# A change to a kernel

A Trainium2 kernel in Tile for eight cores. Each change is traced through the code before it is run; then its result is given, and at the end why.

## The inputs

From the reference program:

~~~python
D_MODEL = 2048
BATCH = 1
SEQ = 256
DEPTH = 1
ATTN_WIDTH = D_MODEL // 2
CONV_WIDTH = D_MODEL - ATTN_WIDTH
HEAD_DIM = 128
N_HEADS = ATTN_WIDTH // HEAD_DIM
IN_COLS = 3 * ATTN_WIDTH + 2 * CONV_WIDTH
BLOCK = 256
TOP_BLOCKS = 3
Q_CHUNK = 16
CONV_K = 31
N_BUCKETS = 32
MAX_DISTANCE = 128
N_GROUPS = 4
EXPERTS_PER_GROUP = 8
N_EXPERTS = N_GROUPS * EXPERTS_PER_GROUP
EXPERT_TOP_K = 2
D_EXPERT = 256
PLE_DIM = 256
ALPHA = (2 * DEPTH) ** 0.25
BETA = (8 * DEPTH) ** -0.25
LN_EPS = 1e-5
kernel_name = "hymba_moba_conformer_hmoe_deepnorm"
_drawn_inputs = setup_float32
def setup_float32(seed: int = 0) -> dict:
    key = jax.random.key(0)
    ks = jax.random.split(key, 24)
    f32 = jnp.float32
    nrm = lambda k, shape, s: jax.random.normal(k, shape, f32) * s
    return {
        "x": nrm(ks[0], (BATCH, SEQ, D_MODEL), 1.0),
        "p": nrm(ks[1], (DEPTH, BATCH, SEQ, PLE_DIM), 1.0),
        "w_in": nrm(ks[2], (DEPTH, D_MODEL, IN_COLS), D_MODEL ** -0.5),
        "conv_w": nrm(ks[3], (DEPTH, CONV_K, CONV_WIDTH), CONV_K ** -0.5),
        "conv_b": nrm(ks[4], (DEPTH, CONV_WIDTH), 0.02),
        "conv_ln_g": 1.0 + nrm(ks[5], (DEPTH, CONV_WIDTH), 0.02),
        "conv_ln_b": nrm(ks[6], (DEPTH, CONV_WIDTH), 0.02),
        "w_out": nrm(ks[7], (DEPTH, ATTN_WIDTH + CONV_WIDTH, D_MODEL), BETA * D_MODEL ** -0.5),
        "rel_bias": nrm(ks[8], (N_BUCKETS, N_HEADS), 0.5),
        "ln1_g": 1.0 + nrm(ks[9], (DEPTH, D_MODEL), 0.02),
        "ln1_b": nrm(ks[10], (DEPTH, D_MODEL), 0.02),
        "router_g_w": nrm(ks[11], (DEPTH, D_MODEL, N_GROUPS), D_MODEL ** -0.5),
        "router_g_b": nrm(ks[12], (DEPTH, N_GROUPS), 0.01),
        "router_e_w": nrm(ks[13], (DEPTH, D_MODEL, N_EXPERTS), D_MODEL ** -0.5),
        "router_e_b": nrm(ks[14], (DEPTH, N_EXPERTS), 0.01),
        "expert_w_gu": nrm(ks[15], (DEPTH, N_EXPERTS, D_MODEL, 2 * D_EXPERT), D_MODEL ** -0.5),
        "expert_w_down": nrm(ks[16], (DEPTH, N_EXPERTS, D_EXPERT, D_MODEL), BETA * D_EXPERT ** -0.5),
        "ln2_g": 1.0 + nrm(ks[17], (DEPTH, D_MODEL), 0.02),
        "ln2_b": nrm(ks[18], (DEPTH, D_MODEL), 0.02),
        "ple_w": nrm(ks[19], (DEPTH, PLE_DIM, D_MODEL), 0.5 * PLE_DIM ** -0.5),
        "ple_gate_w": nrm(ks[20], (DEPTH, D_MODEL, D_MODEL), D_MODEL ** -0.5),
    }
def setup_float32(seed=0):
    import zlib
    import numpy as np
    out = dict(_drawn_inputs(seed))
    spreads = {}
    factors = {'conv_b': 3.532,
     'conv_ln_g': 6.003,
     'conv_ln_b': 5.896,
     'router_g_b': 6.491,
     'router_e_b': 5.383,
     'ln2_g': 2.909,
     'ln2_b': 2.928}
    for name, (base, spread) in spreads.items():
        noise = np.random.default_rng([zlib.crc32(name.encode()), seed]).standard_normal(out[name].shape)
        drawn = base * np.exp(spread * noise) if base else spread * noise
        out[name] = __import__('jax').numpy.asarray(drawn.astype(out[name].dtype))
    for name, factor in factors.items():
        out[name] = (out[name] * factor).astype(out[name].dtype)
    return out
def setup_inputs():
    return {k: jnp.asarray(v).astype(jnp.bfloat16) for k, v in setup_float32(0).items()}
~~~

## The kernel

This version passes the check below.

~~~python
import math
import numpy as np
from concourse import mybir
import concourse.bass as bass
from concourse.libnrt import logical_to_physical_core_id, CoreAddress
from concourse.replica_groups import get_dma_mask_from_physical
BF = mybir.dt.bfloat16
F32 = mybir.dt.float32
I32 = mybir.dt.int32
ALU = mybir.AluOpType
ACT = mybir.ActivationFunctionType
AX = mybir.AxisListType.X
MESH = ("core_a", "core_b", "hbm")
GROUPS = [list(range(8))]
ALPHA = 2.0 ** 0.25
EPS = 1e-5
NEG = -1e30
CAP = 64
def input_shard_spec():
    return {
        "conv_w": (None, None, MESH),
        "conv_b": (None, MESH),
        "conv_ln_g": (None, MESH),
        "conv_ln_b": (None, MESH),
        "rel_bias": (None, MESH),
        "expert_w_gu": (None, MESH, None, None),
        "expert_w_down": (None, MESH, None, None),
        "ple_w": (None, None, MESH),
        "ple_gate_w": (None, None, MESH),
    }
def _route(arm, rank):
    base = arm.logical - arm.logical % 8
    me = logical_to_physical_core_id(base + arm.logical % 8, arm.node_id_4)
    to = logical_to_physical_core_id(base + rank, arm.node_id_4)
    peer = CoreAddress.from_physical(to)
    return dict(pid=peer.pnc, routing_id=peer.rid, dma_engine_mask=get_dma_mask_from_physical(me, to))
def _engines_in(arm, rank):
    base = arm.logical - arm.logical % 8
    to = logical_to_physical_core_id(base + rank, arm.node_id_4)
    return sum(get_dma_mask_from_physical(logical_to_physical_core_id(base + r, arm.node_id_4), to).bit_count() for r in range(8) if r != rank)
def _bucket_onehot():
    n_b, max_d = 32, 128
    x = np.arange(384)
    r = 255 - x
    n = np.maximum(r, 0)
    half = n_b // 2
    nf = np.maximum(n, half).astype(np.float32)
    large = half + (np.log(nf / np.float32(half)) / np.float32(math.log(max_d / half)) * np.float32(n_b - half)).astype(np.int32)
    large = np.minimum(large, n_b - 1)
    b = np.where(n < half, n, large)
    oh = np.zeros((33, 384), np.float32)
    for i in range(384):
        if r[i] >= 0:
            oh[b[i], i] = 1.0
        else:
            oh[32, i] = 1.0
    return oh
def kernel(tc, ins, outs):
    nc = tc.nc
    V, S, T, G = nc.vector, nc.scalar, nc.tensor, nc.gpsimd
    onehot_dram = nc.inline_tensor(_bucket_onehot(), name="bucket_onehot")
    sync_dep = mybir.DependencyInfo(mybir.DependencyClass.Sync, mybir.DependencyReason.DATA)
    def send(cc, k, out, in_, **pattern):
        inc = cc.remote_dma_broadcast_einops(out, in_, remote_sem=cc.sems[k], **pattern)
        cc.wait_inc(cc.sems[k], inc, acquire=[out])
    with (
        tc.sbuf_pool(name="w", bufs=1) as wp,
        tc.sbuf_pool(name="c", bufs=1) as cp,
        tc.sbuf_pool(name="a", bufs=1) as ap,
        tc.sbuf_pool(name="t", bufs=4) as tp_,
        tc.sbuf_pool(name="b", bufs=6) as bp,
        tc.psum_pool(name="ps_mm", bufs=4) as pmm,
        tc.psum_pool(name="ps_sm", bufs=1) as psm,
        tc.psum_pool(name="ps_wm", bufs=1) as pwm,
        tc.psum_pool(name="ps_tp", bufs=2) as ptp,
    ):
        pid = nc.sync.partition_id()
        half_v = nc.vector.partition_id() & 1
        half_s = nc.scalar.partition_id() & 1
        mean_last = []
        def last_trigger():
            return [i for i in nc.cur_bb.bb.instructions if isinstance(i, mybir.InstRemoteDMABroadcastHostgenTriggerAnt)][-1]
        def rstd_of(sums, nm, m=1.0, r=None, behind=None):
            mean = ap.tile([128, 2], F32, name=nm + "_m")
            V.tensor_scalar(mean[:], sums[:, 0:2], 1.0 / m, None, op0=ALU.mult)
            v = ap.tile([128, 2], F32, name=nm + "_v")
            V.tensor_scalar(v[:], sums[:, 2:4], 1.0 / m, EPS, op0=ALU.mult, op1=ALU.add)
            for i in range(2):
                V.scalar_tensor_tensor(v[:, i:i + 1], mean[:, i:i + 1], mean[:, i:i + 1], v[:, i:i + 1], op0=ALU.mult, op1=ALU.subtract)
            last = V.tensor_scalar(v[:], v[:], -1.0, EPS, op0=ALU.mult, op1=ALU.max)
            r = ap.tile([128, 2], F32, name=nm + "_r") if r is None else r
            if behind is None:
                G.tensor_tensor(r[:, 0:2], v[:], nhalf[:], op=ALU.pow)
            else:
                with tc.issue_after(behind):
                    G.tensor_tensor(r[:, 0:2], v[:], nhalf[:], op=ALU.pow)
            mean_last.append(last)
            return mean, r
        wsrc = cp.tile([128, 128], BF, name="wsrc")
        V.memset(wsrc[:], 0.0)
        wps_ = pwm.tile([128, 512], F32, name="wm")
        def keep_clock(n, after=None, w=512):
            if after is None:
                for _ in range(n):
                    T.matmul(wps_[:, 0:w], wsrc[:], wsrc[:].unsqueeze(1).broadcast_to([128, w // 128, 128]), start=True, stop=True)
            else:
                with tc.issue_after(after.ins):
                    for _ in range(n):
                        T.matmul(wps_[:, 0:w], wsrc[:], wsrc[:].unsqueeze(1).broadcast_to([128, w // 128, 128]), start=True, stop=True)
        keep_clock(9)
        warm_act = cp.tile([1, 1], F32, name="warm_act")
        V.memset(warm_act[:], 0.0)
        S.activation(warm_act[:], warm_act[:], ACT.Tanh)
        diag = bp.tile([128, 31, 128], BF, name="diag", tag="big")
        xx = bp.tile([128, 2, 2048], BF, name="xx", tag="big")
        x = xx[:, 0, :].rearrange("p (i f) -> p i f", i=2)
        xT = xx[:, 1, :].rearrange("p (k t) -> p k t", k=8)
        paced = []
        def stream(out, in_, depth=4):
            d = nc.sync.dma_start(out=out, in_=in_)
            if len(paced) >= depth:
                tc.add_manual_dep(d.ins, paced[-depth].ins.name, sync_dep, reason="pace the weight stream")
            paced.append(d)
            return d
        def after(d, op):
            tc.add_manual_dep(d.ins, op.ins.name, sync_dep, reason="the exchange goes first")
        later = []
        cwt = cp.tile([31, 128], BF, name="cwt")
        S.dma_start(out=cwt[:], in_=ins["conv_w"][0])
        gu0 = wp.tile([128, 16, 512], BF, name="wgu0", tag="wgu0")
        S.dma_start(out=gu0[:, 0:2, :], in_=ins["expert_w_gu"][0, 0].rearrange("(k p) c -> p k c", p=128)[:, 0:2, :])
        relb = cp.tile([33, 1], BF, name="relb")
        V.memset(relb[:], NEG)
        S.dma_start(out=relb[0:32, :], in_=ins["rel_bias"][:, :])
        oh_f = tp_.tile([33, 384], F32, name="oh_f", tag="t2k")
        S.dma_start(out=oh_f[:], in_=onehot_dram[:])
        cbr = cp.tile([1, 128], BF, name="cbr")
        S.dma_start(out=cbr[:], in_=ins["conv_b"][:, :])
        for i in range(2):
            nc.sync.dma_start(out=x[:, i, :], in_=ins["x"][0, i * 128:(i + 1) * 128, bass.ds((pid & 1) * 1024, 1024)])
        wi = wp.tile([128, 5, 8, 256], BF, name="wi", tag="wdn")
        for j in (4, 3, 0, 1, 2):
            src = ins["w_in"][0, bass.ds((pid & 1) * 1024, 1024), bass.ds((pid & 6) * 128 + j * 1024, 256)].rearrange("(k p) c -> p k c", p=128)
            for kh in range(2):
                stream(wi[:, j, kh * 4:kh * 4 + 4], src[:, kh * 4:kh * 4 + 4])
        wo = wp.tile([128, 2, 2048], BF, name="wo", tag="wo")
        for r in (0, 1):
            for hh in range(2):
                d = stream(wo[:, r, hh * 1024:(hh + 1) * 1024], ins["w_out"][0, bass.ds(pid * 128 + r * 1024, 128), hh * 1024:(hh + 1) * 1024])
                if r == 0 and hh == 0:
                    wo_first = d
        cgb = cp.tile([1, 2, 128], BF, name="cgb")
        later.append(nc.sync.dma_start(out=cgb[:, 0, :], in_=ins["conv_ln_g"][:, :]))
        later.append(nc.sync.dma_start(out=cgb[:, 1, :], in_=ins["conv_ln_b"][:, :]))
        xown = ap.tile([128, 2, 256], BF, name="xown", tag="xown")
        for i in range(2):
            later.append(nc.sync.dma_start(
                out=xown[:, i, :],
                in_=ins["x"][0, bass.ds(pid * 16 + i * 128, 16), :].rearrange("a (q n) -> q a n", q=8),
            ))
        gu0_src = ins["expert_w_gu"][0, 0].rearrange("(k p) c -> p k c", p=128)
        def gu0_piece(k):
            stream(gu0[:, k * 2:(k + 1) * 2, :], gu0_src[:, k * 2:(k + 1) * 2, :])
        lnr = cp.tile([8, 4, 256], BF, name="lnr")
        for n, nm in enumerate(("ln1_g", "ln1_b")):
            later.append(nc.sync.dma_start(out=lnr[:, n, :], in_=ins[nm][0].rearrange("(q n) -> q n", q=8)))
        gu0_piece(1)
        wrg = cp.tile([128, 8, 8], BF, name="wrg")
        later.append(nc.sync.dma_start(out=wrg[:], in_=ins["router_g_w"][0].rearrange("(q f h) e -> f q (h e)", q=8, h=2)))
        wre = cp.tile([128, 8, 64], BF, name="wre")
        later.append(nc.sync.dma_start(out=wre[:], in_=ins["router_e_w"][0].rearrange("(q f h) e -> f q (h e)", q=8, h=2)))
        gu0_piece(2)
        pt_in = ap.tile([128, 2, 256], BF, name="pt_in")
        later.append(nc.sync.dma_start(out=pt_in[:], in_=ins["p"][0, 0].rearrange("(i p) f -> p i f", p=128)))
        rb = cp.tile([32, 36], BF, name="rb")
        gst = ap.tile([32, 128], BF, name="gst")
        small = [
            (rb[:, 0:4], ins["router_g_b"][0].partition_broadcast(32)),
            (rb[:, 4:36], ins["router_e_b"][0].partition_broadcast(32)),
            (lnr[:, 2, :], ins["ln2_g"][0].rearrange("(q n) -> q n", q=8)),
            (lnr[:, 3, :], ins["ln2_b"][0].rearrange("(q n) -> q n", q=8)),
            (gst[0:16, :], ins["ln2_g"][0].rearrange("(k p) -> k p", p=128)),
            (gst[16:32, :], ins["ln2_b"][0].rearrange("(k p) -> k p", p=128)),
        ]
        def load_small():
            if small:
                dst, src = small.pop(0)
                later.append(nc.sync.dma_start(out=dst, in_=src))
        gu0_piece(3)
        load_small()
        load_small()
        for k in range(4, 8):
            gu0_piece(k)
            if k > 4:
                load_small()
        wgu = [gu0]
        def load_gu(j):
            g = wp.tile([128, 16, 512], BF, name=f"wgu{j}", tag=f"wgu{j}")
            src = ins["expert_w_gu"][0, j].rearrange("(k p) c -> p k c", p=128)
            for k in range(8):
                if j == 2 and k == 4:
                    for kk in range(2):
                        stream(g[:, k * 2 + kk, :], src[:, k * 2 + kk, :])
                    continue
                if j == 1 and k == 5:
                    load_wple()
                stream(g[:, k * 2:(k + 1) * 2, :], src[:, k * 2:(k + 1) * 2, :])
                load_small()
            wgu.append(g)
        wple = wp.tile([128, 2, 256], BF, name="wple")
        mid = []
        def load_wple():
            mid.append(nc.sync.dma_start(out=wple[:], in_=ins["ple_w"][0].rearrange("(k p) c -> p k c", p=128)))
        for j in range(1, 3):
            load_gu(j)
        idb = cp.tile([128, 128], BF, name="idb")
        G.memset(idb[:], 1.0)
        G.affine_select(out=idb[:], in_=idb[:], pattern=[[-1, 128]], compare_op=ALU.is_equal, fill=0.0, base=0, channel_multiplier=1)
        flip = cp.tile([128, 128], BF, name="flip")
        G.memset(flip[:], 1.0)
        G.affine_select(out=flip[:], in_=flip[:], pattern=[[1, 128]], compare_op=ALU.is_equal, fill=0.0, base=-127, channel_multiplier=1)
        upper = cp.tile([128, 128], BF, name="upper")
        G.memset(upper[:], 1.0)
        G.affine_select(out=upper[:], in_=upper[:], pattern=[[1, 128]], compare_op=ALU.is_gt, fill=0.0, base=0, channel_multiplier=-1)
        ones_b = cp.tile([128, 128], BF, name="ones_b")
        G.memset(ones_b[:], 1.0)
        sel = cp.tile([128, 2, 32], BF, name="sel")
        G.memset(sel[:], 0.0)
        ft = cp.tile([16, 8, 16], BF, name="ft")
        G.memset(ft[:], 1.0)
        G.affine_select(out=ft[:], in_=ft[:], pattern=[[0, 8], [1, 16]], compare_op=ALU.is_equal, fill=0.0, base=0, channel_multiplier=-1)
        e8 = cp.tile([8, 8, 16], BF, name="e8")
        G.memset(e8[:], 1.0)
        G.affine_select(out=e8[:], in_=e8[:], pattern=[[1, 8], [0, 16]], compare_op=ALU.is_equal, fill=0.0, base=0, channel_multiplier=-1)
        nhalf = cp.tile([128, 2], F32, name="nhalf")
        G.memset(nhalf[:], -0.5)
        idf = cp.tile([128, 128], F32, name="idf")
        G.tensor_copy(idf[:], idb[:])
        iota_i = cp.tile([128, CAP], I32, name="iota_i")
        G.iota(iota_i[:], pattern=[[1, CAP]], base=1, channel_multiplier=0)
        iota_f = cp.tile([128, CAP], F32, name="iota_f")
        G.tensor_copy(iota_f[:], iota_i[:])
        oh_b = cp.tile([33, 384], BF, name="oh_b")
        G.tensor_copy(oh_b[:], oh_f[:])
        tps = [ptp.tile([128, 4, 256], BF, name="tp") for c in range(2)]
        for i in range(2):
            for k in range(8):
                x_tp = T.transpose(tps[k // 4][:, k % 4, i * 128:(i + 1) * 128], x[:, i, k * 128:(k + 1) * 128], idb[:])
            if i == 0:
                keep_clock(2, x_tp)
        for c in range(2):
            (V.tensor_copy if c == 0 else S.copy)(xT[:, c * 4:(c + 1) * 4, :], tps[c][:])
        cps = ptp.tile([128, 128], BF, name="tp")
        T.transpose(cps[:, 0:31], cwt[:], idb[0:31, 0:31])
        cparh = cp.tile([128, 31], F32, name="cparh")
        V.tensor_scalar(cparh[:], cps[:, 0:31], 0.5, None, op0=ALU.mult)
        bps_ = psm.tile([128, 512], F32, name="sm")
        T.matmul(bps_[:, 0:128], ft[:].rearrange("p q a -> p (q a)"), ft[:].rearrange("p q a -> p (q a)"), start=True, stop=True)
        blk = cp.tile([128, 128], F32, name="blk")
        V.tensor_scalar(blk[:], bps_[:, 0:128], 1.0 / 2048.0, None, op0=ALU.mult)
        for par in range(2):
            V.tensor_copy(sel[:, par, par * 16:par * 16 + 16], bps_[:, 0:16])
        bps = psm.tile([128, 512], F32, name="sm")
        T.matmul(bps[0:1, 0:384], relb[:], oh_b[:], start=True, stop=True)
        rv = cp.tile([1, 384], BF, name="rv")
        S.copy(rv[:], bps[0:1, 0:384])
        hank = cp.tile([128, 256], BF, name="hank")
        rva = rv[:]
        G.dma_start(out=hank[:], in_=bass.AP(tensor=rva.tensor, offset=rva.offset, ap=[list(rva.ap[0]), [1, 128], [1, 256]]))
        st_r = ap.tile([128, 8, 4], F32, name="st_r")
        cw = ap.tile([128, 2, 4], F32, name="cw")
        most8 = ap.tile([1, 8], F32, name="most8")
        pr_s = bp.tile([128, 5, 256], F32, name="pr_s", tag="big")
        pr_r = bp.tile([128, 5, 256], F32, name="pr_r", tag="big")
        mixr = bp.tile([128, 2, 8, 256], BF, name="mixr", tag="big")
        H = bp.tile([128, 8, 2, 256], BF, name="H", tag="big")
        with tc.collective(replica_groups=GROUPS, shared_outs=[pr_r[:], st_r[:], mixr[:], H[:], cw[:], most8[:]], sems=9) as ca:
            def project(j):
                ps = psm.tile([128, 512], F32, name="sm") if j == 2 else pmm.tile([128, 512], F32, name="mm")
                for b in range(2):
                    for k in range(8):
                        if j == 2:
                            T.matmul(ps[:, b * 256:(b + 1) * 256], xT[:, k, b * 128:(b + 1) * 128], wi[:, j, k, :], start=k == 0, stop=k == 7)
                        else:
                            T.matmul(ps[:, b * 256:(b + 1) * 256], wi[:, j, k, b * 128:(b + 1) * 128], xT[:, k, :], start=k == 0, stop=k == 7)
                return ps
            def block(ps, j, side):
                if j == 2:
                    return ps[:].rearrange("p (i c) -> p i c", i=2)[:, :, bass.ds(side * 128, 128)]
                return ps[:, bass.ds(side * 256, 256)]
            def view(t, j):
                return t[:, j, :].rearrange("p (i c) -> p i c", i=2) if j == 2 else t[:, j, :]
            def exchange(k, lo, hi):
                for arm in tc.SwitchCoreId([mybir.EngineType.Pool], n=128):
                    route = _route(arm, (arm.logical % 8) ^ 1)
                    assert route["dma_engine_mask"].bit_count() == 16
                    ca.remote_dma(pr_r[:, lo:hi], pr_s[:, lo:hi], remote_sem=ca.sems[k], **route)
                ca.wait_inc(ca.sems[k], 16, acquire=[pr_r[:, lo:hi]])
            scale_q = 128.0 ** -0.5
            gps = project(4)
            S.copy(view(pr_s, 4), block(gps, 4, 1 - half_s))
            aps = project(3)
            handed = S.copy(view(pr_s, 3), block(aps, 3, 1 - half_s))
            for d in [wo_first] + later:
                after(d, handed)
            for k in range(31):
                V.tensor_scalar(diag[:, k, :], idb[:], cparh[:, k:k + 1], None, op0=ALU.mult)
            exchange(5, 3, 5)
            qps = project(0)
            S.activation(view(pr_s, 0), block(qps, 0, 1 - half_s), ACT.Copy, scale=scale_q)
            kps = project(1)
            S.copy(view(pr_s, 1), block(kps, 1, 1 - half_s))
            exchange(6, 0, 2)
            th = tp_.tile([128, 256], F32, name="th", tag="t1k")
            V.tensor_tensor(th[:], block(gps, 4, half_v), view(pr_r, 4), op=ALU.add)
            S.activation(th[:], th[:], ACT.Tanh, scale=0.5)
            at_ = tp_.tile([128, 256], F32, name="at_", tag="t1k")
            V.tensor_tensor(at_[:], block(aps, 3, half_v), view(pr_r, 3), op=ALU.add)
            upad = ap.tile([128, 288], BF, name="upad")
            V.memset(upad[:, 0:30], 0.0)
            V.scalar_tensor_tensor(upad[:, 30:286], th[:], 1.0, at_[:], op0=ALU.add, op1=ALU.mult)
            yps = pmm.tile([128, 512], F32, name="mm")
            for i in range(2):
                for k in range(31):
                    T.matmul(yps[:, i * 128:(i + 1) * 128], upad[:, k + i * 128:k + i * 128 + 128], diag[:, k, :], start=k == 0, stop=False)
                last_mm = T.matmul(yps[:, i * 128:(i + 1) * 128], ones_b[0:1, :], cbr[:], start=False, stop=True)
            st_s = ap.tile([128, 4], F32, name="st_s")
            ysq = tp_.tile([128, 256], F32, name="ysq", tag="t1k")
            for i in range(2):
                V.tensor_reduce(st_s[:, i:i + 1], yps[:, i * 128:(i + 1) * 128], axis=AX, op=ALU.add)
                sq_op = S.activation(ysq[:, i * 128:(i + 1) * 128], yps[:, i * 128:(i + 1) * 128], ACT.Square, accum_out=st_s[:, 2 + i:3 + i])
            send(ca, 0, st_r[:], st_s[:], repeat="R p f -> S p R f")
            qT = ap.tile([128, 256], BF, name="qT")
            V.scalar_tensor_tensor(qT[:], block(qps, 0, half_v), scale_q, view(pr_r, 0), op0=ALU.mult, op1=ALU.add)
            kT = ap.tile([128, 256], BF, name="kT")
            k_op = V.tensor_tensor(kT[:], block(kps, 1, half_v), view(pr_r, 1), op=ALU.add)
            cgh = cp.tile([128, 2, 128], F32, name="cgh")
            cgp = ptp.tile([128, 512], F32, name="tp")
            with tc.issue_after(last_mm.ins):
                T.matmul(cgp[:, 0:256], ones_b[0:1, :], cgb[:].rearrange("p a c -> p (a c)"), start=True, stop=True)
            with tc.issue_after(sq_op.ins):
                S.activation(cgh[:].rearrange("p a c -> p (a c)"), cgp[:, 0:256], ACT.Copy, scale=0.5)
            probs = ap.tile([128, 2, 256], BF, name="probs", tag="probs")
            for i in range(2):
                w = 128 * (i + 1)
                sp = pmm.tile([128, 512], F32, name="mm")
                T.matmul(sp[:, 0:w], qT[:, i * 128:(i + 1) * 128], kT[:, 0:w], start=True, stop=False)
                qk_mm = T.matmul(sp[:, 0:w], flip[:], hank[:, 128 * (1 - i):128 * (1 - i) + w], start=False, stop=True)
                with tc.issue_after(sq_op.ins):
                    mx = ap.tile([128, 1], F32, name=f"mx{i}")
                    V.tensor_reduce(mx[:], sp[:, 0:w], axis=AX, op=ALU.max, negate=True)
                    pe = tp_.tile([128, 256], F32, name=f"pe{i}", tag="t1k")
                    sm = ap.tile([128, 1], F32, name=f"smx{i}")
                    S.activation(pe[:, 0:w], sp[:, 0:w], ACT.Exp, bias=mx[:], accum_out=sm[:])
                    rs = ap.tile([128, 1], F32, name=f"rs{i}")
                    V.reciprocal(rs[:], sm[:])
                    V.tensor_scalar(probs[:, i, 0:w], pe[:, 0:w], rs[:], None, op0=ALU.mult)
            with tc.issue_after(qk_mm.ins):
                vps = project(2)
            v_op = S.copy(view(pr_s, 2), block(vps, 2, 1 - half_s))
            after(paced[17], sq_op)
            for d in paced[18:22]:
                after(d, v_op)
            exchange(8, 2, 3)
            cst = ap.tile([128, 4], F32, name="cst")
            V.tensor_reduce(cst[:], st_r[:].rearrange("p r f -> p f r"), axis=AX, op=ALU.add)
            cmu, crs = rstd_of(cst, "cv", 1024.0)
            ptt = ptp.tile([128, 3, 128], BF, name="tp")
            for n, (i, jt) in enumerate(((0, 0), (1, 0), (1, 1))):
                ptt_tp = T.transpose(ptt[:, n, :], probs[:, i, jt * 128:(jt + 1) * 128], idb[:])
            keep_clock(16, ptt_tp, 256)
            yc = tp_.tile([128, 256], F32, name="yc", tag="t1k")
            yt = tp_.tile([128, 256], F32, name="yt", tag="t1k")
            ysl = ap.tile([128, 2, 128], BF, name="ysl")
            for i in range(2):
                V.scalar_tensor_tensor(yc[:, i * 128:(i + 1) * 128], yps[:, i * 128:(i + 1) * 128], cmu[:, i:i + 1], cgh[:, 0, :], op0=ALU.subtract, op1=ALU.mult)
            for i in range(2):
                yc_op = V.scalar_tensor_tensor(yc[:, i * 128:(i + 1) * 128], yc[:, i * 128:(i + 1) * 128], crs[:, i:i + 1], cgh[:, 1, :], op0=ALU.mult, op1=ALU.add)
            S.activation(yt[:], yc[:], ACT.Tanh)
            vt = ap.tile([128, 2, 128], BF, name="vt")
            with tc.issue_after(yc_op.ins):
              V.tensor_tensor(vt[:], block(vps, 2, half_v), view(pr_r, 2), op=ALU.add)
            pTt = ap.tile([128, 3, 128], BF, name="pTt")
            with tc.issue_after(yc_op.ins):
                V.tensor_copy(pTt[:], ptt[:])
            ops_ = pmm.tile([128, 512], F32, name="mm")
            T.matmul(ops_[:, 0:128], vt[:, 0, :], pTt[:, 0, :], start=True, stop=True)
            T.matmul(ops_[:, 128:256], vt[:, 0, :], pTt[:, 1, :], start=True, stop=False)
            pv_mm = T.matmul(ops_[:, 128:256], vt[:, 1, :], pTt[:, 2, :], start=False, stop=True)
            catT = ap.tile([128, 2, 256], BF, name="catT", tag="catT")
            cat_op = S.copy(catT[:, 0, :], ops_[:, 0:256])
            V.scalar_tensor_tensor(ysl[:].rearrange("p i c -> p (i c)"), yt[:], 1.0, yc[:], op0=ALU.add, op1=ALU.mult)
            ytp = ptp.tile([128, 256], BF, name="tp")
            for i in range(2):
                T.transpose(ytp[:, i * 128:(i + 1) * 128], ysl[:, i, :], idb[:])
            V.tensor_copy(catT[:, 1, :], ytp[:])
            mixs = bp.tile([128, 8, 2, 256], BF, name="mixs", tag="big")
            of = bp.tile([128, 2, 8, 256], BF, name="of", tag="big")
            n_ev = 0
            for i in range(2):
                for nb in range(4):
                    ps = pmm.tile([128, 512], F32, name="mm")
                    for r in range(2):
                        mix_mm = T.matmul(ps[:], catT[:, r, i * 128:(i + 1) * 128], wo[:, r, nb * 512:(nb + 1) * 512], start=r == 0, stop=r == 1)
                    mix_cp = (V.tensor_copy if n_ev % 2 == 0 else S.copy)(mixs[:, nb * 2:nb * 2 + 2, i, :], ps[:].rearrange("p (q n) -> p q n", q=2))
                    if n_ev == 3:
                        after(mid[0], mix_cp)
                    if n_ev == 6:
                        with tc.issue_after(mix_cp.ins):
                            V.memset(of[:], 0.0)
                    if n_ev == 7:
                        for d in paced[26:30]:
                            after(d, mix_cp)
                    n_ev += 1
                send(ca, 1 if i == 0 else 7, mixr[:, i], mixs[:, :, i, :], rearrange="R (S a) q f -> S (R a) q f", sizes={"a": 16, "q": 8})
            lnt = cp.tile([128, 4, 256], BF, name="lnt")
            for n in range(2):
                lnps = ptp.tile([128, 512], F32, name="tp")
                with tc.issue_after(mix_mm.ins):
                    T.matmul(lnps[:], e8[:].rearrange("p q a -> p (q a)"), lnr[:, n * 2:n * 2 + 2, :].rearrange("p g n -> p (g n)"), start=True, stop=True)
                with tc.issue_after(mix_cp.ins):
                    S.copy(lnt[:, n * 2:n * 2 + 2, :].rearrange("p g n -> p (g n)"), lnps[:])
            lnp = {nm: lnt[:, n, :] for n, nm in enumerate(("ln1_g", "ln1_b", "ln2_g", "ln2_b"))}
            keep_clock(15, pv_mm, 256)
            load_gu(3)
            wdn = wp.tile([128, 8, 2048], BF, name="wdn", tag="wdn")
            srd = ins["expert_w_down"][0].rearrange("j (k p) c -> p (j k) c", p=128)
            for nb in range(4):
                for jp in range(4):
                    stream(wdn[:, jp * 2:jp * 2 + 2, nb * 512:(nb + 1) * 512], srd[:, jp * 2:jp * 2 + 2, nb * 512:(nb + 1) * 512], 4 if nb < 3 else 7)
            wg = wp.tile([128, 16, 256], BF, name="wg", tag="wo")
            srg = ins["ple_gate_w"][0].rearrange("(k p) c -> p k c", p=128)
            for k in range(4):
                stream(wg[:, k * 4:(k + 1) * 4, :], srg[:, k * 4:(k + 1) * 4, :])
            def stats_of(pss, mm, resid, nm):
                st = ap.tile([128, 4], F32, name=nm + "st")
                z = tp_.tile([128, 2, 256], F32, name=nm + "z", tag="t2k")
                sq = tp_.tile([128, 2, 256], F32, name=nm + "sq", tag="t2k")
                for i in range(2):
                    V.scalar_tensor_tensor(z[:, i, :], resid[:, i, :], ALPHA, pss[i][:, 0:256], op0=ALU.mult, op1=ALU.add, accum_out=st[:, i:i + 1])
                    S.activation(sq[:, i, :], z[:, i, :], ACT.Square, accum_out=st[:, 2 + i:3 + i])
                sps = psm.tile([128, 512], F32, name="sm")
                smm = T.matmul(sps[:, 0:4], blk[:], st[:], start=True, stop=True)
                if nm == "l1":
                    keep_clock(10, mm, 128)
                    keep_clock(10, smm, 128)
                return z, sps
            h = ap.tile([128, 2, 256], F32, name="h")
            hb = ap.tile([128, 2, 256], BF, name="hb")
            pss = []
            for i in range(2):
                ps = pmm.tile([128, 512], F32, name="mm")
                for par in range(2):
                    for g in range(4):
                        l1_mm = T.matmul(ps[g * 32:(g + 1) * 32, 0:256], sel[:, par, :], mixr[:, i, 2 * g + par, :], start=par == 0, stop=par == 1, tile_position=(0, g * 32))
                pss.append(ps)
            z1, ms1 = stats_of(pss, l1_mm, xown, "l1")
            pT = ap.tile([128, 2, 256], BF, name="pT")
            pps = ptp.tile([128, 2, 256], BF, name="tp")
            for i in range(2):
                for k in range(2):
                  with tc.issue_after(l1_mm.ins):
                    T.transpose(pps[:, k, i * 128:(i + 1) * 128], pt_in[:, i, k * 128:(k + 1) * 128], idb[:])
            S.copy(pT[:], pps[:])
            pwp = psm.tile([128, 512], F32, name="sm")
            for i in range(2):
                for k in range(2):
                  with tc.issue_after(l1_mm.ins):
                    T.matmul(pwp[:, i * 256:(i + 1) * 256], pT[:, k, i * 128:(i + 1) * 128], wple[:, k, :], start=k == 0, stop=k == 1)
            pw = ap.tile([128, 2, 256], F32, name="pw")
            S.activation(pw[:].rearrange("p i n -> p (i n)"), pwp[:], ACT.Copy, scale=0.5)
            zg = tp_.tile([128, 2, 256], F32, name="zg", tag="t2k")
            for i in range(2):
                zg_op = G.tensor_tensor(zg[:, i, :], z1[:, i, :], lnp["ln1_g"], op=ALU.mult)
            mu1, r1 = rstd_of(ms1, "l1")
            nmu = ap.tile([128, 2], F32, name="nmu")
            V.tensor_scalar(nmu[:], mu1[:], -1.0, None, op0=ALU.mult)
            for i in range(2):
              with tc.issue_after(mean_last[-1].ins):
                V.scalar_tensor_tensor(zg[:, i, :], lnp["ln1_g"], nmu[:, i:i + 1], zg[:, i, :], op0=ALU.mult, op1=ALU.add)
            hsum = ap.tile([128, 2], F32, name="hsum")
            for i in range(2):
                V.scalar_tensor_tensor(h[:, i, :], zg[:, i, :], r1[:, i:i + 1], lnp["ln1_b"], op0=ALU.mult, op1=ALU.add, accum_out=hsum[:, i:i + 1])
            for i in range(2):
                hb_op = S.copy(hb[:, i, :], h[:, i, :])
            for d in paced[34:36]:
                after(d, hb_op)
            send(ca, 2, H[:].rearrange("p q i n -> p q (i n)"), hb[:].rearrange("p i n -> p (i n)"), repeat="R (q a) f -> S (R a) q f", sizes={"a": 16, "q": 8})
            wrb = cp.tile([128, 16, 36], F32, name="wrb")
            with tc.issue_after(zg_op.ins):
                G.tensor_copy(wrb[:, :, 0:4], wrg[:].rearrange("p q (h e) -> p (q h) e", h=2))
                G.tensor_copy(wrb[:, :, 4:36], wre[:].rearrange("p q (h e) -> p (q h) e", h=2))
            hps = ptp.tile([128, 512], F32, name="tp")
            for i in range(2):
                for hf in range(2):
                    c = hf * 2 + i
                    T.transpose(hps[:, c * 128:(c + 1) * 128], h[:, i, hf::2], idf[:])
            hT = tp_.tile([128, 2, 8, 2, 16], F32, name="hT", tag="t2k")
            for hf in range(2):
                (V.tensor_copy if hf == 0 else S.copy)(hT[:, hf].rearrange("p q i a -> p i q a"), hps[:, hf * 256:(hf + 1) * 256].rearrange("p (i q a) -> p i q a", i=2, q=8))
            lps = psm.tile([128, 512], F32, name="sm")
            n_mm = 0
            for hf in range(2):
                for q in range(8):
                    r_mm = T.matmul(lps[0:32, 0:36], hT[:, hf, q].rearrange("p i a -> p (i a)"), wrb[:, q * 2 + hf, :], start=n_mm == 0, stop=n_mm == 15)
                    n_mm += 1
            keep_clock(16, l1_mm, 128)
            keep_clock(23, r_mm, 256)
            lg = ap.tile([32, 36], F32, name="lg")
            V.tensor_tensor(lg[:], lps[0:32, 0:36], rb[:], op=ALU.add)
            ngm = ap.tile([32, 1], F32, name="ngm")
            V.tensor_reduce(ngm[:], lg[:, 0:4], axis=AX, op=ALU.max, negate=True)
            eg = ap.tile([32, 4], F32, name="eg")
            sg = ap.tile([32, 1], F32, name="sg")
            S.activation(eg[:], lg[:, 0:4], ACT.Exp, bias=ngm[:], accum_out=sg[:])
            gneg = ap.tile([32, 4], F32, name="gneg")
            V.tensor_scalar(gneg[:], lg[:, 0:4], ngm[:], -NEG, op0=ALU.add, op1=ALU.mult)
            le = ap.tile([32, 4, 8], F32, name="le")
            V.tensor_tensor(le[:], lg[:, 4:36].rearrange("p (g e) -> p g e", g=4), gneg[:].unsqueeze(2).broadcast_to([32, 4, 8]), op=ALU.add)
            le2 = le[:].rearrange("p g e -> p (g e)")
            t8 = ap.tile([32, 8], F32, name="t8")
            V.max(t8[:], le2)
            ee = ap.tile([32, 1], F32, name="ee")
            S.activation(ee[:], t8[:, 0:1], ACT.Exp, scale=-1.0, bias=t8[:, 1:2])
            m1 = ap.tile([32, 32], F32, name="m1")
            V.tensor_scalar(m1[:], le2, t8[:, 0:1], None, op0=ALU.is_equal)
            m2 = ap.tile([32, 32], F32, name="m2")
            V.tensor_scalar(m2[:], le2, t8[:, 1:2], None, op0=ALU.is_equal)
            den = ap.tile([32, 1], F32, name="den")
            V.scalar_tensor_tensor(den[:], ee[:], 1.0, sg[:], op0=ALU.add, op1=ALU.mult)
            V.reciprocal(den[:], den[:])
            top = V.scalar_tensor_tensor(m1[:], m2[:], ee[:], m1[:], op0=ALU.mult, op1=ALU.add)
            for d in paced[36:40]:
                after(d, top)
            c1 = ap.tile([32, 32], F32, name="c1")
            V.tensor_scalar(c1[:], m1[:], den[:], None, op0=ALU.mult)
            send(ca, 3, cw[:], c1[:], rearrange="R (i a) (S j) -> S (R a) i j", sizes={"i": 2, "a": 16, "j": 4})
            msk = ap.tile([128, 2, 4], BF, name="msk")
            V.tensor_scalar(msk[:], cw[:], 0.0, None, op0=ALU.is_gt)
            cps2 = psm.tile([128, 512], F32, name="sm")
            T.matmul(cps2[:, 0:4], upper[:], msk[:, 0, :], start=True, stop=True)
            T.matmul(cps2[:, 4:8], upper[:], msk[:, 1, :], start=True, stop=False)
            T.matmul(cps2[:, 4:8], ones_b[:], msk[:, 0, :], start=False, stop=True)
            T.matmul(cps2[:, 8:12], ones_b[:], msk[:, 0, :], start=True, stop=False)
            cps_mm = T.matmul(cps2[:, 8:12], ones_b[:], msk[:, 1, :], start=False, stop=True)
            pos = ap.tile([128, 8], F32, name="pos")
            V.scalar_tensor_tensor(pos[:], cps2[:, 0:8], 1.0, msk[:].rearrange("p i j -> p (i j)"), op0=ALU.add, op1=ALU.mult)
            most = ap.tile([1, 1], F32, name="most")
            V.tensor_reduce(most[:], cps2[0:1, 8:12], axis=AX, op=ALU.max)
            keep_clock(4, cps_mm, 256)
            send(ca, 4, most8[:], most[:], repeat="R p f -> S p (R f)")
        P = ap.tile([128, 8, CAP], BF, name="P")
        xg = bp.tile([128, 16, 256], BF, name="xg", tag="big")
        yb = bp.tile([128, 2, 4, 512], BF, name="yb", tag="big")
        fs = bp.tile([128, 8, 2, 256], BF, name="fs", tag="big")
        PT = ap.tile([128, 4, 128], BF, name="PT")
        aths = [ap.tile([128, 2, CAP], F32, name=f"ath{j}") for j in range(4)]
        avs = [ap.tile([128, 2, CAP], F32, name=f"av{j}") for j in range(4)]
        acts = [ap.tile([128, 2, CAP], BF, name=f"at{j}") for j in range(4)]
        def Pi(t, i, st):
            return t[:, i * 4 + st * 2:i * 4 + st * 2 + 2, :].rearrange("p j s -> p (j s)")
        def Pall(t, i):
            return t[:, i * 4:(i + 1) * 4, :].rearrange("p j s -> p (j s)")
        gcol = cp.tile([128, 16], F32, name="gcol")
        gcb = cp.tile([128, 32], BF, name="gcb")
        def gate_up(PT, acts, fill):
            for i in range(2):
                V.tensor_tensor(P[:, i * 4:i * 4 + 4], pos[:, i * 4:i * 4 + 4].unsqueeze(2).broadcast_to([128, 4, CAP]), iota_f[:].unsqueeze(1).broadcast_to([128, 4, CAP]), op=ALU.is_equal)
            PW = ap.tile([128, 8, CAP], BF, name="PW", tag="PW")
            G.tensor_tensor(PW[:], P[:], cw[:].rearrange("p i j -> p (i j)").unsqueeze(2).broadcast_to([128, 8, CAP]), op=ALU.mult)
            for kb in range(8):
                ps = pmm.tile([128, 512], F32, name="mm")
                for kk in range(2):
                    k = kb * 2 + kk
                    for i in range(2):
                        T.matmul(ps[:, kk * 256:(kk + 1) * 256], H[:, k // 2, i, (k % 2) * 128:(k % 2 + 1) * 128], Pall(P, i), start=i == 0, stop=i == 1)
                (V.tensor_copy if kb % 2 == 0 else S.copy)(xg[:, kb * 2:(kb + 1) * 2, :].rearrange("p k s -> p (k s)"), ps[:])
            for j in range(4):
                gp = pmm.tile([128, 4, CAP], F32, name="mm")
                if j == 0:
                    T.matmul(gp[:].rearrange("p f s -> p (f s)"), wsrc[:], wsrc[:].unsqueeze(1).broadcast_to([128, 2, 128]), start=True, stop=False)
                    for k in range(16):
                        for ft_ in range(4):
                            T.matmul(gp[:, ft_, :], wgu[j][:, k, ft_ * 128:(ft_ + 1) * 128], xg[:, k, j * CAP:(j + 1) * CAP], start=False, stop=k == 15 and ft_ == 3)
                else:
                    for ft_ in range(4):
                        for k in range(16):
                            gu_mm = T.matmul(gp[:, ft_, :], wgu[j][:, k, ft_ * 128:(ft_ + 1) * 128], xg[:, k, j * CAP:(j + 1) * CAP], start=k == 0, stop=k == 15)
                S.activation(aths[j][:], gp[:, 0:2, :], ACT.Tanh, scale=0.5)
                V.scalar_tensor_tensor(avs[j][:], aths[j][:], 1.0, gp[:, 0:2, :], op0=ALU.add, op1=ALU.mult)
                V.tensor_tensor(acts[j][:], avs[j][:], gp[:, 2:4, :], op=ALU.mult)
                if j == 1:
                    tps = ptp.tile([128, 4, 128], BF, name="tp")
                    for st in range(2):
                        for i in range(2):
                            with tc.issue_after(gu_mm.ins):
                                T.transpose(tps[:, st * 2 + i, :], Pi(PW, i, st), idb[:])
                    V.tensor_copy(PT[:], tps[:])
                if j == 1 and fill:
                    gtp = ptp.tile([128, 32], BF, name="tp")
                    with tc.issue_after(gu_mm.ins):
                        T.transpose(gtp[:], gst[:], idb[0:32, 0:32])
                    V.tensor_copy(gcol[:], gtp[:, 0:16])
                    V.tensor_copy(gcb[:], gtp[:])
                    hsp = psm.tile([128, 512], F32, name="sm")
                    with tc.issue_after(gu_mm.ins):
                        T.matmul(hsp[:, 0:2], blk[:], hsum[:], start=True, stop=True)
                    V.tensor_copy(hsum[:], hsp[:, 0:2])
                    for i in range(2):
                        V.tensor_scalar(h[:, i, :], h[:, i, :], hsum[:, i:i + 1], None, op0=ALU.subtract)
        def down(nb, acts, y):
            for st in range(2):
                ps = pmm.tile([128, 512], F32, name="mm")
                for k in range(2):
                    for jj in range(2):
                        j = st * 2 + jj
                        T.matmul(ps[jj * CAP:(jj + 1) * CAP, :], acts[j][:, k, :], wdn[:, j * 2 + k, nb * 512:(nb + 1) * 512], start=k == 0, stop=k == 1, tile_position=(0, jj * CAP))
                if st == 0:
                    V.tensor_scalar(y(st, nb), ps[:], 0.5, None, op0=ALU.mult)
                else:
                    S.activation(y(st, nb), ps[:], ACT.Copy, scale=0.5)
        def combine(nb, PT, y, accumulate):
            for i in range(2):
                ps = pmm.tile([128, 512], F32, name="mm")
                for st in range(2):
                    mm = T.matmul(ps[:], PT[:, st * 2 + i, :], y(st, nb), start=st == 0, stop=st == 1)
                dst = fs[:, nb * 2:nb * 2 + 2, i, :]
                src = ps[:].rearrange("p (q n) -> p q n", q=2)
                if accumulate:
                    V.tensor_tensor(dst, src, dst, op=ALU.add)
                else:
                    (V.tensor_copy if i == 0 else S.copy)(dst, src)
            return mm
        def y_main(st, nb):
            return yb[:, st, nb, :]
        gate_up(PT, acts, True)
        fr = bp.tile([128, 4, 2, 512], BF, name="fr", tag="big")
        def to_owners(cb, k, dst, nb):
            inc = cb.remote_dma_broadcast_einops(dst[:, nb], fs[:, nb * 2:nb * 2 + 2].rearrange("p q i n -> p q (i n)"), remote_sem=cb.sems[k], rearrange="R (S a) q f -> S (R a) q f", sizes={"a": 16, "q": 2})
            return inc
        gwc = ap.tile([128, 256], F32, name="gwc")
        cbc = ap.tile([128, 256], F32, name="cbc")
        with tc.collective(replica_groups=GROUPS, shared_outs=[fr[:]], sems=4) as cb:
            incs = []
            down(0, acts, y_main)
            for nb in range(4):
                if nb < 3:
                    down(nb + 1, acts, y_main)
                f_mm = combine(nb, PT, y_main, False)
                incs.append(to_owners(cb, nb, fr, nb))
            after(paced[-1], f_mm)
            cbp = pmm.tile([128, 512], F32, name="mm")
            with tc.issue_after(f_mm.ins):
                for kk in range(12):
                    for hh in range(2):
                        T.matmul(cbp[hh * 64:(hh + 1) * 64, 0:256], gcb[:, hh * 16 + kk:hh * 16 + kk + 1].broadcast_to([128, 64]), wg[:, kk, :], start=kk == 0, stop=False, tile_position=(0, hh * 64))
            keep_clock(4, f_mm)
            for nb in range(4):
                cb.wait_inc(cb.sems[nb], incs[nb], acquire=[fr[:, nb]])
        gT = yb[:].rearrange("p s b f -> p (s b f)").rearrange("p (i r f) -> p i r f", i=2, r=8)
        h2c = ap.tile([128, 2, 256], BF, name="h2c")
        rst = ap.tile([128, 4], F32, name="rst")
        h2b = ap.tile([128, 2, 256], BF, name="h2b")
        h2T = ap.tile([128, 2, 16, 2, 8], BF, name="h2T", tag="catT")
        late = [mybir.EngineType.PE, mybir.EngineType.DVE, mybir.EngineType.Activation, mybir.EngineType.Pool, mybir.EngineType.SP]
        fr2 = of[:].rearrange("p i r n -> p (i r n)").rearrange("p (b q f) -> p b q f", b=4, q=2)
        def finish(cd, k, again):
            nm = "l3" if again else "l2"
            pss = [pmm.tile([128, 512], F32, name="mm") for i in range(2)]
            for nb in range(4):
                for i in range(2):
                    for q in range(2):
                        l2_mm = T.matmul(pss[i][nb * 32:(nb + 1) * 32, 0:256], sel[:, q, :], (fr2 if again else fr)[:, nb, q, i * 256:(i + 1) * 256], start=q == 0, stop=q == 1, tile_position=(0, nb * 32))
            if not again:
                with tc.issue_after(l2_mm.ins):
                    for kk in range(12, 16):
                        for hh in range(2):
                            T.matmul(cbp[hh * 64:(hh + 1) * 64, 0:256], gcb[:, hh * 16 + kk:hh * 16 + kk + 1].broadcast_to([128, 64]), wg[:, kk, :], start=False, stop=kk == 15, tile_position=(0, hh * 64))
            z2, ms2 = stats_of(pss, l2_mm, h, nm)
            for i in range(2):
                tp2 = ptp.tile([128, 2, 128], F32, name="tp")
                for hf in range(2):
                    l2_tp = T.transpose(tp2[:, hf, :], z2[:, i, hf * 128:(hf + 1) * 128], idf[:])
                h2T_op = V.tensor_tensor(h2T[:, i].rearrange("p a h q -> p h q a"), tp2[:].rearrange("p h (q a) -> p h q a", q=8), gcol[:].rearrange("p (q h) -> p h q", h=2).unsqueeze(3).broadcast_to([128, 2, 8, 16]), op=ALU.mult)
                send(cd, k + i, gT[:, i], h2T[:, i].rearrange("p a h q -> p (a h q)"), repeat="R p f -> S p R f")
            if not again:
                keep_clock(6, l2_tp, 256)
                for hh in range(2):
                    S.activation(gwc[hh * 64:(hh + 1) * 64, :], cbp[0:64, 0:256], ACT.Copy, scale=-1.0)
                    S.copy(cbc[hh * 64:(hh + 1) * 64, :], cbp[64:128, 0:256])
            rm = ap.tile([128, 4], F32, name="rm" + nm)
            trig = last_trigger()
            with tc.issue_after(h2T_op.ins):
                mu2, _ = rstd_of(ms2, nm, 1.0, rm, trig)
            V.tensor_tensor(rm[:, 2:4], mu2[:], rm[:, 0:2], op=ALU.mult)
            send(cd, k + 2, rst[:], rm[0:16, :], repeat="R a i -> S (R a) i")
            for i in range(2):
                with tc.issue_after(mean_last[-1].ins):
                    V.scalar_tensor_tensor(z2[:, i, :], z2[:, i, :], mu2[:, i:i + 1], lnp["ln2_g"], op0=ALU.subtract, op1=ALU.mult)
                V.scalar_tensor_tensor(h2b[:, i, :], z2[:, i, :], rm[:, i:i + 1], lnp["ln2_b"], op0=ALU.mult, op1=ALU.add)
            send(cd, k + 3, h2c[:].rearrange("p i n -> p (i n)"), h2b[:].rearrange("p i n -> p (i n)"), rearrange="R (S a) f -> S (R a) f", sizes={"a": 16})
            base = tp_.tile([128, 2, 256], F32, name="base", tag="t2k")
            for i in range(2):
                gv = gT[:, i].rearrange("p r (a h q) -> p (r a) h q", h=2, q=8)
                V.scalar_tensor_tensor(base[:, i, :], gwc[:], rst[:, 2 + i:3 + i], cbc[:], op0=ALU.mult, op1=ALU.add)
                parts = ((0, 256),) if i == 0 else ((0, 128), (128, 128))
                for lo, w in parts:
                    c = slice(lo, lo + w)
                    dst = hb[:, i, c] if again else of[:, i, 0, c]
                    ps = pmm.tile([128, 512], F32, name="mm")
                    for kk in range(16):
                        T.matmul(ps[:, 0:w], gv[:, :, kk % 2, kk // 2], wg[:, kk, c], start=kk == 0, stop=kk == 15)
                    tg = tp_.tile([128, 256], F32, name=f"tg{i}", tag="t1k")
                    first = V.scalar_tensor_tensor(tg[:, 0:w], ps[:, 0:w], rst[:, i:i + 1], base[:, i, c], op0=ALU.mult, op1=ALU.add)
                    if i == 1 and lo == 0 and not again:
                        tc.add_manual_dep(first.ins, prev_o.ins.name, mybir.DependencyInfo(mybir.DependencyClass.NoSync, mybir.DependencyReason.DATA), reason="finish the first half first")
                    S.activation(tg[:, 0:w], tg[:, 0:w], ACT.Tanh, scale=0.5)
                    V.scalar_tensor_tensor(tg[:, 0:w], tg[:, 0:w], 1.0, pw[:, i, c], op0=ALU.add, op1=ALU.mult)
                    prev_o = V.tensor_tensor(dst, tg[:, 0:w], h2c[:, i, c], op=ALU.add)
                if again:
                    dst = xg[:].rearrange("p k s -> p (k s)").rearrange("p (i r n) -> p i r n", i=2, r=8)[:, i]
                    send(cd, k + 4 + i, dst, hb[:, i, :], repeat="R p f -> S p R f")
                    nc.sync.dma_start(out=outs[0][0, i * 128:(i + 1) * 128, :], in_=dst.rearrange("p r n -> p (r n)"))
                    continue
                for arm in tc.SwitchCoreId([mybir.EngineType.Pool], n=128):
                    r = arm.logical % 8
                    if r == 0:
                        cd.wait_inc(cd.sems[k + 4 + i], _engines_in(arm, 0), acquire=[of[:, i]])
                    else:
                        cd.remote_dma(of[:, i, r, :], of[:, i, 0, :], remote_sem=cd.sems[k + 4 + i], **_route(arm, 0))
                with tc.If(pid == 0):
                    nc.sync.dma_start(out=outs[0][0, i * 128:(i + 1) * 128, :], in_=of[:, i].rearrange("p r n -> p (r n)"))
        all_most = ap.tile([1, 1], F32, name="all_most")
        V.tensor_reduce(all_most[:], most8[:], axis=AX, op=ALU.max)
        most_i = ap.tile([1, 1], I32, name="most_i")
        V.tensor_copy(most_i[:], all_most[:])
        with tc.collective(replica_groups=GROUPS, shared_outs=[gT[:], h2c[:], of[:], rst[:], xg[:]], sems=13) as cd:
            finish(cd, 0, False)
            most_v = nc.values_load(most_i[:], engines=late, min_val=0, max_val=256)
            with tc.If(most_v > CAP):
                V.memset(fs[:], 0.0)
                with tc.For_i(0, 256 // CAP):
                    gate_up(PT, acts, False)
                    for nb in range(4):
                        down(nb, acts, y_main)
                        combine(nb, PT, y_main, True)
                    V.tensor_scalar(pos[:], pos[:], -float(CAP), None, op0=ALU.add)
                total = 0
                for nb in range(4):
                    total += to_owners(cd, 12, fr2, nb)
                cd.wait_inc(cd.sems[12], total, acquire=[of[:]])
                finish(cd, 6, True)
~~~

## The check

Each version is built for the chip and then run in the instruction-level simulator with its race detector on. The run must end, and the outputs must be finite and agree with the reference within bounds. A version can fail by a data race, a semaphore race, a deadlock, NaN or inf, wrong values, a read of memory that it has not written, or a refusal by the build. The simulator fills memory that was never written with NaN and refuses most reads of bytes that still belong to an earlier tile. Tile gives a tile its slot at its first write; tiles of one tag take their slots in the order in which the code first writes them, while other ready work may be reordered; a deadlock over slots is found when the kernel is built.

## Change 1, to the kernel above

~~~diff
--- before.py
+++ after.py
@@ -544,9 +544,10 @@
             T.matmul(cps2[:, 8:12], ones_b[:], msk[:, 0, :], start=True, stop=False)
             cps_mm = T.matmul(cps2[:, 8:12], ones_b[:], msk[:, 1, :], start=False, stop=True)
             pos = ap.tile([128, 8], F32, name="pos")
-            V.scalar_tensor_tensor(pos[:], cps2[:, 0:8], 1.0, msk[:].rearrange("p i j -> p (i j)"), op0=ALU.add, op1=ALU.mult)
+            V.scalar_tensor_tensor(pos[:], cps2[:, 0:8], 41.0, msk[:].rearrange("p i j -> p (i j)"), op0=ALU.add, op1=ALU.mult)
             most = ap.tile([1, 1], F32, name="most")
             V.tensor_reduce(most[:], cps2[0:1, 8:12], axis=AX, op=ALU.max)
+            V.tensor_scalar(most[:], most[:], 40.0, None, op0=ALU.add)
             keep_clock(4, cps_mm, 256)
             send(ca, 4, most8[:], most[:], repeat="R p f -> S p (R f)")
         P = ap.tile([128, 8, CAP], BF, name="P")
@@ -730,11 +731,13 @@
                         cd.remote_dma(of[:, i, r, :], of[:, i, 0, :], remote_sem=cd.sems[k + 4 + i], **_route(arm, 0))
                 with tc.If(pid == 0):
                     nc.sync.dma_start(out=outs[0][0, i * 128:(i + 1) * 128, :], in_=of[:, i].rearrange("p r n -> p (r n)"))
+        rdy = ap.tile([1, 1], F32, name="rdy")
+        rdy8 = ap.tile([1, 8], F32, name="rdy8")
         all_most = ap.tile([1, 1], F32, name="all_most")
         V.tensor_reduce(all_most[:], most8[:], axis=AX, op=ALU.max)
         most_i = ap.tile([1, 1], I32, name="most_i")
         V.tensor_copy(most_i[:], all_most[:])
-        with tc.collective(replica_groups=GROUPS, shared_outs=[gT[:], h2c[:], of[:], rst[:], xg[:]], sems=13) as cd:
+        with tc.collective(replica_groups=GROUPS, shared_outs=[gT[:], h2c[:], of[:], rst[:], xg[:], rdy8[:]], sems=14) as cd:
             finish(cd, 0, False)
             most_v = nc.values_load(most_i[:], engines=late, min_val=0, max_val=256)
             with tc.If(most_v > CAP):
@@ -745,6 +748,10 @@
                         down(nb, acts, y_main)
                         combine(nb, PT, y_main, True)
                     V.tensor_scalar(pos[:], pos[:], -float(CAP), None, op0=ALU.add)
+                V.memset(of[:], 0.0)
+                V.tensor_copy(rdy[:], of[0:1, 1, 7, 255:256])
+                send(cd, 13, rdy8[:], rdy[:], repeat="R p f -> S p (R f)")
+                V.tensor_tensor(fs[0:1, :, 0, 0:8], fs[0:1, :, 0, 0:8], rdy8[:].unsqueeze(1).broadcast_to([1, 8, 8]), op=ALU.add)
                 total = 0
                 for nb in range(4):
                     total += to_owners(cd, 12, fr2, nb)
~~~

### Trace

1. The diff, in order.
   - `pos` takes the constant 41.0 in place of 1.0.
   - `most` gains 40 in place before its broadcast on `ca.sems[4]`.
   - Two `ap` tiles are new: `rdy` [1,1] F32 and `rdy8` [1,8] F32. `rdy8` joins `shared_outs`, and `sems` goes from 13 to 14.
   - After the `For_i`: a memset of `of`, a copy of one element to `rdy`, a send on `cd.sems[13]`, and an add of `rdy8` into `fs[0:1, :, 0, 0:8]`.

2. Slot numbers. A selected token with n earlier ones gets (n+41)·1, and an unselected one gets 0. Trip 0 matches 1..64, so n = 0..23 lands in slots 41..64. Each trip then subtracts 64: n = 24..87 is matched in trip 1, n = 88..151 in trip 2, n = 152..215 in trip 3. Unselected tokens go 0, -64, -128, -192 and never match `iota_f`. With 256 tokens, two choices and 32 experts the mean load is 16, so a load above 216 is far from expected for these inputs.

3. Is the branch the same on every core? `most8` holds all eight values and each core takes their maximum, so `most_v > CAP` agrees everywhere. It is taken when some load exceeds 24, which is likely. If none does, all slots fit 1..64 and the first pass is complete. The `max_val=256` bound corresponds to the same load of 216.

4. Does the repeated pass give right values? `fs` is zeroed and `combine(..., True)` adds each trip's part. `h` loses its mean only when `fill` is true, so not again. `gwc`, `cbc`, `pw` and `lnp` persist. The extra bf16 rounding affects only tokens whose two experts fall in different trips: a small error. The first pass's partial output is overwritten through `xg` by the second output DMA.

5. `H` must survive into the loop. At `fr` the live "big" tiles are `H`, `of`, `xg`, `yb`, `fs` and `fr`: six for `bufs=6`, with `mixs` already sent. The diff adds no "big" tile.

6. Can a peer write `fr2`, which is `of`, while this core still uses it? Core 0's output DMA reads `of`, and other cores' `remote_dma` reads `of[:, i, 0, :]`. The memset rewrites all of `of`, so Tile orders it behind those local reads and behind core 0's `acquire=[of[:, i]]`. The `rdy` copy reads a byte of that memset, and the send reads `rdy`. A peer's `to_owners` follows its own wait for all eight arrivals only if something links them.

7. That link is the `fs` add. It covers q = 0..7 on partition 0, i = 0, columns 0..7. Each `to_owners` reads `fs[:, nb*2:nb*2+2]`: q 0,1 for nb 0 and q 6,7 for nb 3. All four sources overlap the add's output, and the add reads `rdy8`, acquired by `wait_inc` on semaphore 13. Every sender thus waits for every core's memset.

8. Values of the add: `of` is zero, so `rdy` is 0 and all eight columns of `rdy8` arrive as 0. `fs` is unchanged. Shapes are [1,8,8] on both sides, all SBUF, all starting at partition 0. The VectorE ops used handle bf16 and F32 here.

9. Other remote targets in the second `finish`: `gT`, `rst`, `h2c`, `xg`. On a given core the first pass reads `gT` in matmuls, and `rst` and `h2c` in vector ops, all ahead of the last `prev_o` into `of`, which the memset follows. `gT` is also `yb`, reused by `down`. Its last `combine` read precedes the `fs` sends, and peers start the second `gT` send only after semaphore 12 counts all cores' parts. `xg` is read before `acts`, hence before `fs`. These are closed by `cd.wait_inc(cd.sems[12], total, acquire=[of[:]])`.

10. Could semaphores clash? The first pass uses 0..5, the second 6..11, `fr2` uses 12, and the handshake 13. Index 13 is within 14, with one wait for one broadcast.

11. Deadlock? All eight cores enter the branch and each sends `rdy` before it waits. The send depends only on first-pass work: core 0's own wait needs peers' first-pass sends, which come ahead of the branch. No cycle forms. The new `ap` tiles have their own names and add tens of bytes.

12. Weighing: no fault was found. The riskiest access is the remote write into `of`, closed by the `fs` add of `rdy8` behind the memset. What remains is bf16 rounding and whether the rarely taken branch is exact. The forecast is a pass.

Verdict before the run: it passes the check (chance of passing: 77 in 100).

### Result

The version passed the check.

## Why change 1 passed

A near version failed with a data race:

~~~text
concourse.bass_interp.WorkerRaceCondition: Worker process crashed during simulation: 1 (exit code 1), 2 (exit code 1), 3 (exit code 1), 4 (exit code 1), 5 (exit code 1), 6 (exit code 1), 7 (exit code 1), 8 (exit code 1)
Worker 1 raised bass_rust.RaceCondition: Multi-core race on of_979: prior op issued by core 0, current op issued by core 2 (detected on core 0)
WRITE(of_979) without proper synchronization with prior op READ(of_979) that updates DMAHW1_88 to 192, but this WRITE only waited on DMAHW1_88 >= 176. The prior op is SDMA packets on HWDGE queue of SP (qSPDynamicHW) engines 0,1,2,3,4,5,6,7,8,9,10,11,12,13,14,15 (#84 on engine 0).
[cut]
~~~

From that version to this one:

~~~diff
--- before.py
+++ after.py
@@ -732,9 +732,11 @@
                 with tc.If(pid == 0):
                     nc.sync.dma_start(out=outs[0][0, i * 128:(i + 1) * 128, :], in_=of[:, i].rearrange("p r n -> p (r n)"))
+        rdy = ap.tile([1, 1], F32, name="rdy")
+        rdy8 = ap.tile([1, 8], F32, name="rdy8")
         all_most = ap.tile([1, 1], F32, name="all_most")
         V.tensor_reduce(all_most[:], most8[:], axis=AX, op=ALU.max)
         most_i = ap.tile([1, 1], I32, name="most_i")
         V.tensor_copy(most_i[:], all_most[:])
-        with tc.collective(replica_groups=GROUPS, shared_outs=[gT[:], h2c[:], of[:], rst[:], xg[:]], sems=13) as cd:
+        with tc.collective(replica_groups=GROUPS, shared_outs=[gT[:], h2c[:], of[:], rst[:], xg[:], rdy8[:]], sems=14) as cd:
             finish(cd, 0, False)
             most_v = nc.values_load(most_i[:], engines=late, min_val=0, max_val=256)
@@ -747,4 +749,8 @@
                         combine(nb, PT, y_main, True)
                     V.tensor_scalar(pos[:], pos[:], -float(CAP), None, op0=ALU.add)
+                V.memset(of[:], 0.0)
+                V.tensor_copy(rdy[:], of[0:1, 1, 7, 255:256])
+                send(cd, 13, rdy8[:], rdy[:], repeat="R p f -> S p (R f)")
+                V.tensor_tensor(fs[0:1, :, 0, 0:8], fs[0:1, :, 0, 0:8], rdy8[:].unsqueeze(1).broadcast_to([1, 8, 8]), op=ALU.add)
                 total = 0
                 for nb in range(4):
~~~

The place most easily broken is `of`, which carries two roles. In the first pass core 0 reads it with `nc.sync.dma_start(out=outs[0][0, i * 128:(i + 1) * 128, :], in_=of[:, i]...)`; in the repeat every core pushes into it as `fr2`. A sender's local waits cannot cover core 0's output DMA.

The near version lacks the handshake, and its message shows this: core 2's WRITE to `of_979` met core 0's READ that raises `DMAHW1_88` to 192, while only 176 was ordered. The reader is a DMA on SP's queue, and only the two output DMAs read `of` on that queue; the message does not say which half it was. The count falls one DMA, 16, short.

Here `V.memset(of[:], 0.0)` must wait for all local reads of `of`, that DMA included. `rdy` copies one bf16 element of the memset, and `send(cd, 13, rdy8[:], rdy[:], ...)` follows. `wait_inc` itself holds no engine; it makes later accesses of `rdy8` wait for all eight pushes. The add into `fs[0:1, :, 0, 0:8]` is such an access, and each `to_owners` source overlaps its output. So no push leaves before every core has released `of`. The add puts in zeros, so values stand. The deciding rule comes from the code and the message: a remote write needs an order behind the receiver's reads.

On a chip. No chip run of this version is shown, and a pass in the simulator leaves that open.

The trace in hindsight. Steps 6 to 8 decided it: memset, `rdy`, the send on 13, then the `fs` add before all four `to_owners`.

Step 2 holds: trip 3 covers n = 152..215, so 216 tokens fit, and the slot counts recount correctly. Step 12 is false in "the rarely taken branch": with 40 added to `most`, any load above 24 enters it, as step 3 says, and the near version, which has the same threshold, raced on the `to_owners` push inside it. Step 6's "a byte" is one bf16 element, two bytes. 

Step 3's "likely" was a guess about the routing loads; the near version's race between a remote write and core 0's read fits the branch being entered, with 176 against 192. Step 2's expected load is likewise a guess from the mean, 256·2/32 = 16. The pass settles the doubt about bf16 rounding in the simulator.

To carry over. When a buffer that a local DMA still reads becomes the target of peers' pushes, check that each receiver's release reaches every sender before its push: here through a memset of the buffer, a broadcast, and a write into the push's source.
